# A change to a kernel

A Trainium2 kernel in raw Bass. Each change is traced through the code before it is run; then its result is given, and at the end why.

## The inputs

From the reference program:

~~~python
D_MODEL = 1024
BATCH = 1
SEQ = 256
DEPTH = 2
HEAD_DIM = 64
N_HEADS_A = D_MODEL // (2 * HEAD_DIM)
N_HEADS_B = D_MODEL // (2 * HEAD_DIM)
N_HEADS_C = D_MODEL // (2 * HEAD_DIM)
A_WIDTH = N_HEADS_A * HEAD_DIM
B_WIDTH = N_HEADS_B * HEAD_DIM
HYB_IN = 3 * A_WIDTH + 3 * B_WIDTH + N_HEADS_B
DIFF_QK = 2 * N_HEADS_C * HEAD_DIM
DIFF_V = N_HEADS_C * 2 * HEAD_DIM
D_FF = 2816
CONV_WIDTH = 3
ROPE_THETA = 10000.0
DILATED_PATTERNS = ((128, 1), (512, 4), (2048, 16))
BLOCK_Q = 128
NORM_EPS = 1e-6
SUBLN_EPS = 1e-5
N_EVEN = (DEPTH + 1) // 2
N_ODD = DEPTH // 2
CHUNK = 64
Q_BLOCK = 128
EPS = 1e-6
A_HEADS = 8
A_NOPE = 64
A_ROPE = 32
A_VDIM = 64
A_QLORA = 256
A_KVLORA = 128
B_HEADS = 4
B_DIM = 64
POOL_WINDOWS = (2, 4, 8, 16)
POOL_CH = 64
A_WIDTH_2 = A_HEADS * A_VDIM
B_WIDTH_2 = B_HEADS * B_DIM
C_WIDTH = len(POOL_WINDOWS) * POOL_CH
D_MIX = A_WIDTH_2 + B_WIDTH_2 + C_WIDTH
A_IN = A_QLORA + A_KVLORA + A_ROPE
B_IN = 3 * B_WIDTH_2
D_IN = A_IN + B_IN + C_WIDTH
def setup_inputs(seed=0):
    out = dict(first_inputs(seed))
    for name, value in second_inputs(seed + 1).items():
        if name != "x":
            out[name + "_2"] = value
    return out
def setup_inputs(seed=0):
    import zlib
    import numpy as np
    out = dict(_drawn_inputs(seed))
    spreads = {}
    factors = {'q_norm_g_2': 5.3,
     'kv_norm_g_2': 3.049,
     'final_g_2': 21.821,
     'pool_scale_2': 2.824,
     'b_group_2': 15.222}
    for name, (base, spread) in spreads.items():
        noise = np.random.default_rng([zlib.crc32(name.encode()), seed]).standard_normal(out[name].shape)
        drawn = base * np.exp(spread * noise) if base else spread * noise
        out[name] = __import__('jax').numpy.asarray(drawn.astype(out[name].dtype))
    for name, factor in factors.items():
        out[name] = (out[name] * factor).astype(out[name].dtype)
    return out
~~~

## The kernel

This version passes the check below. Parts that the changes do not touch are left out, as marked.

~~~python
import math
import numpy as np
import concourse.bass as bass
from concourse import mybir
from contextlib import ExitStack
F32 = mybir.dt.float32
F32R = mybir.dt.float32r
ALU = mybir.AluOpType
ACT = mybir.ActivationFunctionType
AX = mybir.AxisListType
P = 128
S = 256
NT = S // P
D = 1024
KT = D // P
# ... lines 16 to 21 left out
EG = NE // NG
# ... lines 23 to 35 left out
C_HYB = 1
C_HYB_OUT = C_HYB + 12
C_FFN = [C_HYB_OUT + 4, 0]
C_DIFF = C_FFN[0] + 3 * NFB
C_DIFF_OUT = C_DIFF + 12
# ... lines 41 to 47 left out
S_LAYER = [C_LAYER[0], C_LAYER[0] + C_MOE]
# ... lines 49 to 51 left out
CAP = 64
NPAIR = NE // 2
# ... lines 54 to 80 left out
    at, out = 0, {}
# ... lines 82 to 85 left out
SMALL, SMALL_N = _columns([
# ... lines 87 to 89 left out
CONST, CONST_N = _columns([
    ("ident", P), ("ones", P), ("minus_half", 16), ("upper", P), ("dilated", 384), ("causal", 384), ("chunked", 384),
    ("strict", 384), ("cos_q", NT * HD), ("sin_q", NT * HD), ("cos_k", NT * HD), ("sin_k", NT * HD),
    ("cos_m", NT * 32), ("sin_m", NT * 32), ("pool", 4 * 384), ("iota", 8), ("iota64", 8),
    ("inv_c", 4),
    ("before", P), ("slot", P), ("chunk_of", 24)])
MLA_BANKS = (2, 0)
# ... lines 97 to 107 stand in the diff
def build(nc, x, stream, router, small, const, fgain, out):
    es = ExitStack()
    with es:
        def sb(name, shape, dt=F32):
            return es.enter_context(nc.sbuf_tensor(name, shape, dt))
# ... lines 113 to 120 left out
        tok = sb("tok", [P, NT, D])
        xh_at = -(-nc.sbuf_base // 32) * 32
        xh = sb("x_high", [P, KT, S], F32R)
        xl = sb("x_low", [P, KT, S], F32R)
# ... lines 125 to 143 left out
        den = sb("den", [P, 16, NT])
        rden = sb("rden", [P, 16, NT])
# ... lines 146 to 169 left out
        gain_sub = sb("gain_sub", [P, 1])
        lamb = sb("lam", [P, 8])
# ... lines 172 to 209 left out
        router_wh, router_wl = (sb(f"router_{n}", [P, KT * (NG + NE)], F32R) for n in ("high", "low"))
# ... lines 211 to 213 left out
        B = [es.enter_context(nc.psum_tensor(f"bank{i}", [P, 512], F32)) for i in range(8)]
# ... lines 215 to 219 left out
        ssq_ready, rstd_ready, tok_ready = map(sem, ("ssq_ready", "rstd_ready", "tok_ready"))
        pool_step = sem("pool_step")
        t_done, t_high, t_low = map(sem, ("t_done", "t_high_ready", "t_low_ready"))
        h_ready, bank_done = sem("h_ready"), sem("bank_done")
        dve_step, act_step = sem("dve_step"), sem("act_step")
# ... lines 225 to 227 left out
        s_done, nm_ready, p_ready, p_tr, pT_ready, pv_done, o_done = map(sem, (
# ... lines 229 to 235 left out
        head_normed = sem("heads_normed")
# ... lines 237 to 258 left out
        def cs(name, a=0, b=None):
            lo, hi = CONST[name]
            return con[:, lo + a:hi if b is None else lo + b]
        def ps(name, a=0, b=None):
            lo, hi = SMALL[name]
            return sml[:, lo + a:hi if b is None else lo + b]
        ident = cs("ident")
        @block.sync
        def _(sync):
# ... lines 268 to 320 left out
            for l in range(LAYERS):
                last = S_LAYER[l] + C_MOE - 1
# ... lines 323 to 332 left out
        def _(pool):
            step = [0]
            def link(ins):
                step[0] += 1
                ins.then_inc(pool_step, 1)
                pool.wait_ge(pool_step, step[0])
# ... lines 339 to 352 left out
            for j in range(8):
                pool.wait_ge(hss_ready, j + 1)
                cols = slice(2 * j, 2 * j + 2)
                link(nc.gpsimd.tensor_scalar(msq[:, cols], hss[:, cols], 1.0 / P, SUB_EPS, ALU.mult, ALU.add))
                nc.gpsimd.tensor_tensor(hrs[:, cols], msq[:, cols], cs("minus_half", 0, 2), ALU.pow).then_inc(hrs_ready, 1)
                if j < 7:
                    pool.wait_ge(hrs_ready, j + 1)
                    o = tok[:, :, j * P:(j + 1) * P]
                    nc.gpsimd.tensor_tensor(o, o, hrs[:, cols].unsqueeze(2).broadcast_to([P, NT, P]), ALU.mult)\
                        .then_inc(head_normed, 1)
            rms(True)
            rms()
            for l in range(LAYERS):
# ... lines 366 to 371 left out
                link(nc.gpsimd.tensor_scalar(msq[:, 4:8], msq[:, 0:4], 1.0, EPS, ALU.mult, ALU.add))
# ... lines 373 to 375 left out
                with pool.If(pool.value_load(route_i[0:1, 0:1], min_val=0, max_val=1)):
                    for e in range(NE):
                        pool.wait_ge(over_turn[l], 3 + 12 * e if e else 1)
                        for j, c in enumerate((expert_up(l, e), expert_up(l, e) + 1, expert_down(l, e))):
# ... lines 380 to 382 left out
        def _(act):
            step = [0]
            norm = [0]
            def link(ins):
                step[0] += 1
                ins.then_inc(act_step, 1)
                act.wait_ge(act_step, step[0])
            def split(c, off=0):
# ... lines 391 to 396 left out
                for half in range(2):
                    cols = slice(half * n, half * n + n)
                    act.wait_ge(half_in[u][half], (off + c // RING) * 16 + 16)
                    nc.scalar.activation(wh[:, u, cols], raw[:, u, cols], ACT.Copy).then_inc(w_high, 1)
            def rms(additions, by_half=False):
                for i, (t, half) in enumerate(HALVES[by_half]):
                    if additions:
                        act.wait_ge(h_ready, 4 * (additions - 1) + i + 1)
                    elif half == 0:
                        act.wait_ge(x_in[t], 16)
# ... lines 407 to 420 stand in the diff
                for t in range(NT):
                    act.wait_ge(qk_tr, 2 * n + t + 1)
                    nc.scalar.activation(dst[0:rows, tile:tile + 4, t * P:(t + 1) * P],
                                         B[6 + t][0:rows, :].rearrange("p (a s) -> p a s", a=4), ACT.Copy)\
                        .then_inc(qkT_ready, 1)
            def copy_v(c, banks, at, src=None):
                act.wait_ge(chunk_used, c + 1)
                for t in range(NT):
                    nc.scalar.activation(v[:, t, at:at + 512], B[banks + t][:, :], ACT.Copy).then_inc(v_ready, 1)
            def softmaxes(first, heads, between=None):
                for a in heads:
                    if a >= 2:
                        act.wait_ge(p_tr, first + a - 1)
                    for t, lo, hi in ((0, 0, 128), (1, 128, 384)):
                        act.wait_ge(nm_ready, 2 * (first + a) + t + 1)
                        ins = nc.scalar.activation(pr[:, a % 2, lo:hi], sm[:, a % 2, lo:hi], ACT.Exp,
                                                   bias=nmax[:, a, t:t + 1], scale=-1.0,
                                                   accum_out=den[:, a, t:t + 1])
                    ins.then_inc(p_ready, 1)
                    if between is not None:
                        between(a)
            def head_squares(a):
                if a % 2 and a >= 3:
                    j = (a - 3) // 2
                    act.wait_ge(o_done, 16 + 2 * j + 2)
                    for t in range(NT):
                        ins = nc.scalar.activation(gate[:, t, j % 2 * P:(j % 2 + 1) * P],
                                                   tok[:, t, j * P:(j + 1) * P], ACT.Square,
# ... lines 449 to 465 left out
            def glu(l):
                c0 = C_FFN[l]
                nc_b, nc_w = SMALL["conv_b"][0] + l * FT, SMALL["conv_w"][0] + l * 3 * FT
                def tile(f, fi, u, c, off, lookahead):
# ... lines 470 to 474 left out
                    nc.scalar.activation(conv[:, u, :], B[4 + u][:, 0:S], ACT.Identity, bias=bcol,
                                         scale=wcol).then_inc(conv_init, 1)
# ... lines 477 to 480 left out
                def high_part(fi, u, buf, free):
                    act.wait_ge(hid_ready, fi + 1)
                    if free is not None:
                        act.wait_ge(chunk_used, free)
                    nc.scalar.activation(gh[:, buf, u, :], hid[:, u, :], ACT.Copy).then_inc(g_high, 1)
# ... lines 486 to 503 left out
            def moe(l):
# ... lines 505 to 512 left out
                def spread_copy(q):
                    act.wait_ge(spread_done, q0 + q + 1)
                    turned = B[1 if q else 2][:, 0:NT * (P + 2 * NE)].rearrange("p (t n) -> p t n", t=NT)
                    nc.scalar.activation(spread[:, q % 3, :, :], turned[:, :, 0:P], ACT.Copy).then_inc(spread_ready, 1)
# ... lines 517 to 521 left out
                for p in range(NPAIR):
# ... lines 523 to 530 left out
                    nc.scalar.activation(hidT[:, :, :], B[0][:, 0:2 * P].rearrange("p (k s) -> p k s", k=2), ACT.Copy)\
# ... lines 532 to 534 left out
                    for half in range(2 * (p % 2)):
# ... lines 536 to 539 left out
                        nc.scalar.activation(ys_high[:, half * 512:(half + 1) * 512], B[2 + half][:, :], ACT.Copy)\
# ... lines 541 to 543 left out
                with act.If(overflow):
                    turn_is = over_turn[l]
                    act.wait_ge(turn_is, 2)
                    for k in range(KT):
                        ins = nc.scalar.activation(xg[0][:, k, :], B[k // 2][:, (k % 2) * S:(k % 2 + 1) * S], ACT.Copy,
                                                   scale=ps("norm2_g", l * KT + k, l * KT + k + 1))
                    ins.then_inc(turn_is, 1)
                    with act.Fori(0, NE) as e:
                        for t in range(NT):
# ... lines 553 to 555 left out
                            nc.scalar.activation(hidT[:, :, :], B[1][:, 0:2 * P].rearrange("p (k s) -> p k s", k=2), ACT.Copy)\
# ... lines 557 to 564 left out
            high(T_L0, xh, lambda k: ps("attn_g", k, k + 1), 0)
# ... lines 566 to 575 left out
            high(T_L0O, xh, one, C_HYB_OUT)
            plain(C_HYB_OUT, 3)
            rms(1, True)
            high(T_F0, xh, lambda k: ps("ffn_g", k, k + 1), C_FFN[0])
            split(C_FFN[0] - 1 + AHEAD)
            glu(0)
            rms(2)
            high(T_L1, xh, lambda k: ps("attn_g", KT + k, KT + k + 1), C_DIFF)
            act.wait_ge(lam_sum, 1)
# ... lines 585 to 592 stand in the diff
            split(C_FFN[1] - 1 + AHEAD)
            glu(1)
            rms(4)
            for l in range(LAYERS):
                c0 = S_LAYER[l]
                rms(5 + 2 * l)
                high(t_layer(l, 0), xh, lambda k: ps("norm1_g", l * KT + k, l * KT + k + 1), c0)
                plain(c0, 2)
                act.wait_ge(chunk_used, c0 + 2)
                for t in range(NT):
                    for j, (a, b) in enumerate(((0, 256), (256, 384))):
# ... lines 604 to 607 left out
                high(t_layer(l, 1), ch, lambda k: ps("c_g", l * 3 + k, l * 3 + k + 1), c0)
# ... lines 609 to 612 left out
                def stick(function, first, n, ready, done, x, **kw):
                    for i in range(first, first + n):
                        act.wait_ge(ready, 4 * l + i + 1)
                        nc.scalar.activation(x[:, i, :], x[:, i, :], function, **kw).then_inc(done, 1)
                def mla_plain(i, at, with_v):
# ... lines 618 to 620 left out
                    for t in range(NT):
                        src = B[first + t][:, 0:512 if with_v else 384].rearrange("p (a d) -> p a d", a=4)
                        if with_v:
                            nc.scalar.activation(v[:, t, 256 * (i % 2):256 * (i % 2) + 256].rearrange("p (a d) -> p a d", a=4),
                                                 src[:, :, HD:2 * HD], ACT.Copy).then_inc(v_ready, 1)
                        nc.scalar.activation(mla_tok[i % 2][:, t, :].rearrange("p (a d) -> p a d", a=4)[:, :, 0:HD],
                                             src[:, :, 0:HD], ACT.Copy).then_inc(mla_q_copied, 1)
# ... lines 628 to 640 left out
                def other_mixers(a):
                    if a == 2:
                        act.wait_ge(pool_d, l + 1)
                        for j in range(2):
                            ins = nc.scalar.activation(dT[:, 2 * j:2 * j + 2, :],
                                                       B[6 + j][0:HD, :].rearrange("p (g s) -> p g s", g=2), ACT.Copy)
# ... lines 647 to 650 left out
                high(t_layer(l, 2), xh, one, c0 + C_OUT2)
# ... lines 652 to 654 left out
                nc.scalar.activation(router_wh[:, :], router_raw, ACT.Copy).then_inc(router_high, 1)
                plain(c0 + C_OUT2, 2)
                rms(6 + 2 * l, True)
                high(t_layer(l, 3), xh, lambda k: ps("norm2_g", l * KT + k, l * KT + k + 1), c0 + C_MOE)
                for t in range(NT):
                    nc.scalar.activation(tok_high[:, t, :], tok[:, t, :], ACT.Copy).then_inc(tok_high_ready, 1)
# ... lines 661 to 665 left out
        def _(dve):
            step = [0]
            tt, ts, stt = nc.vector.tensor_tensor, nc.vector.tensor_scalar, nc.vector.scalar_tensor_tensor
            def link(ins):
                step[0] += 1
                ins.then_inc(dve_step, 1)
                dve.wait_ge(dve_step, step[0])
# ... lines 673 to 683 left out
                    split(c + AHEAD)
            def normed(n):
                dve.wait_ge(rstd_ready, 2 * n + 1)
                ts(tok[:, 0, :], h[:, 0, :], rstd[:, 0:1], None, ALU.mult).then_inc(tok_ready, 1)
                dve.wait_ge(rstd_ready, 2 * n + 2)
# ... lines 689 to 699 stand in the diff
            def rope(n, c, banks, cos, sin):
                dve.wait_ge(chunk_used, c + 1)
                for t in range(NT):
                    src = B[banks + t][:, :].rearrange("p (a d) -> p a d", a=8)
                    co = cs(cos, t * HD, (t + 1) * HD).unsqueeze(1).broadcast_to([P, 8, HD])
# ... lines 705 to 712 left out
                    tt(qk_tok[:, t, :], rope_a[:, t, :], rope_b[:, t, :], ALU.add).then_inc(qk_tok_ready, 1)
            def scaled(n, c, banks, parts):
                dve.wait_ge(chunk_used, c + 1)
                for t in range(NT):
                    dve.wait_ge(qk_tr, 2 * (n - 1) + t + 1)
                    for a, b, f in parts:
                        ins = ts(qk_tok[:, t, a:b], B[banks + t][:, a:b], f, None, ALU.mult)
                    ins.then_inc(qk_tok_ready, 1)
            def attention(first, n, masks, scale, dv, diff, between=None, score_bank=0, turned_bank=6, score_banks=2):
                def scores(a):
                    dve.wait_ge(s_done, first + a + 1)
                    if a >= 2:
                        dve.wait_ge(p_ready, first + a - 1)
                    for t, lo, hi in ((0, 0, 128), (1, 128, 384)):
                        nc.vector.tensor_tensor_reduce(
                            sm[:, a % 2, lo:hi], B[score_bank + a % score_banks][:, lo:hi], masks(a)[:, lo:hi], -scale, 3e38,
# ... lines 729 to 744 stand in the diff
                    dve.wait_ge(dve_step, scale_step[a])
                    dve.wait_ge(pv_done, first + a + 1)
                    z = B[4 + a // 2 % 2][:, 0:4 * dv]
                    if not diff:
                        r = rden[:, a - 1:a + 1, :].rearrange("p j t -> p t j").unsqueeze(3).broadcast_to([P, NT, 2, dv])
                        o = tok[:, :, (a - 1) * dv:(a + 1) * dv].rearrange("p t (j d) -> p t j d", j=2)
                        tt(o, z.rearrange("p (t j d) -> p t j d", t=NT, j=2), r, ALU.mult).then_inc(o_done, 2)
                        return
                    r = rden[:, a - 1:a + 1, :].unsqueeze(3).broadcast_to([P, 2, NT, dv])
                    both = conv.rearrange("p j (t d) -> p j t d", t=NT)
# ... lines 755 to 761 stand in the diff
                    scores(1)
                def rest():
                    probs(0)
# ... lines 765 to 773 stand in the diff
                return start, rest
            def last_head_norm():
                dve.wait_ge(hrs_ready, 8)
                for t in range(NT):
                    o = tok[:, t, 7 * P:8 * P]
                    ins = ts(o, o, hrs[:, 14 + t:15 + t], None, ALU.mult)
                dve.wait_ge(head_normed, 7)
                ins.then_inc(tok_ready, 2)
            banks_read = [0]
            def add_bank(t, half, c):
                if c is None:
                    banks_read[0] += 1
                    dve.wait_ge(bank_done, banks_read[0])
# ... lines 787 to 789 left out
                tt(h[:, t, cols], h[:, t, cols], B[2 * half + t][:, :], ALU.add).then_inc(h_ready, 1)
            def out_projection(c0, more=True):
                split(c0 + AHEAD)
                split(c0 + 1 + AHEAD)
                for half in range(2):
                    add_bank(0, half, None)
                    add_bank(1, half, c0 + 2 * half + 1)
                    if half == 0 and more:
                        split(c0 + 2 + AHEAD)
            def glu(l):
                c0 = C_FFN[l]
                cw = SMALL["conv_w"][0] + l * 3 * FT
                def tile(f, fi, u, buf):
# ... lines 803 to 805 left out
                    stt(conv[:, u, 1:S], B[4 + u][:, 0:S - 1], w1, conv[:, u, 1:S], ALU.mult, ALU.add)\
                        .then_inc(conv_ready, 1)
                    dve.wait_ge(conv_ready, fi * 2 + 1)
                    stt(conv[:, u, 2:S], B[4 + u][:, 0:S - 2], w0, conv[:, u, 2:S], ALU.mult, ALU.add)\
# ... lines 810 to 831 left out
            def route(l):
# ... lines 833 to 845 left out
                def token_low(t):
                    dve.wait_ge(tok_high_ready, NT * l + t + 1)
                    tt(tok_low[:, t, :], tok[:, t, :], tok_high[:, t, :].bitcast(F32), ALU.subtract).then_inc(tok_low_ready, 1)
# ... lines 849 to 852 left out
                ts(rT, B[0][0:n, 0:S], bias, None, ALU.add).then_inc(r_biased, 1)
# ... lines 854 to 869 left out
                both = rw[:, 10:18:7, 0:NT * EG].rearrange("p j (t e x) -> p t e j x", t=NT, x=2)
# ... lines 871 to 902 left out
            def moe(l):
                p0, q0 = l * NPAIR, l * NQUAD
                def slots_odd(g, j, bank):
                    dve.wait_ge(gx_done, 4 * (l * NG + g) + j + 1)
                    gain = ps("norm2_g", l * KT + 2 * j, l * KT + 2 * j + 2).unsqueeze(2).broadcast_to([P, 2, 4 * CAP])
# ... lines 908 to 917 left out
                def add():
# ... lines 919 to 935 left out
                for p in range(NPAIR):
# ... lines 937 to 939 left out
                    stt(m_hidden[:, :], m_gate[:, :], comb[:, p:p + 1], B[0][:, DE:2 * DE], ALU.mult, ALU.mult).then_inc(m_hid, 1)
# ... lines 941 to 969 left out
            def gained(n, ready):
                dve.wait_ge(fg_in, 16 * ready)
                for t in range(NT):
                    dve.wait_ge(rstd_ready, 2 * n + t + 1)
                    stt(h[:, t, :], h[:, t, :], rstd[:, t:t + 1], fg[:, :], ALU.mult, ALU.mult).then_inc(h_ready, 2)
# ... lines 975 to 988 left out
            ts(gain_sub[:, :], ps("subln"), 1.0 - LAM_INIT, None, ALU.mult).then_inc(lam_sum, 1)
            dve.wait_ge(const_in, 16)
            dve.wait_ge(f_z, 1)
            stt(f_w[1], f_w[0], -1.0, f_w[0], ALU.mult, ALU.min).then_inc(f_neg, 1)
            link(ts(f_w[4], f_w[0], -1.0, 0.0, ALU.mult, ALU.max))
            dve.wait_ge(f_ln, 1)
            dve.wait_ge(f_neg, 1)
            link(tt(f_w[5], f_w[4], f_w[3], ALU.add))
            link(nc.vector.memset(f_w[2], 1.0))
            nc.vector.tensor_tensor_scan(f_w[4], f_w[2], f_w[5], 0.0, ALU.mult, ALU.add)\
                .then_inc(negc_ready, 1)
            def forget_masks(first):
                for i in range(first, first + 4):
# ... lines 1002 to 1004 left out
                    tt(forget_mask[i][:, 0:P], rows[:, 0:P], cs("causal", 0, P), ALU.add)
                    tt(forget_mask[i][:, P:384], rows, cs("causal", P, 384), ALU.add).then_inc(fmask_ready, 1)
            def projections(c0, qk_first, kinds, start, between=None):
                for g in range(6):
# ... lines 1009 to 1013 left out
                    if between is not None and g in (2, 3):
# ... lines 1015 to 1029 left out
            nc.vector.engine_nop().then_inc(tok_ready, 2)
            low(T_L0O, xl, xh, one)
            out_projection(C_HYB_OUT)
            normed(1)
            low(T_F0, xl, xh, lambda k: ps("ffn_g", k, k + 1))
            split(C_FFN[0] - 1 + AHEAD)
            glu(0)
            normed(2)
            low(T_L1, xl, xh, lambda k: ps("attn_g", KT + k, KT + k + 1))
            dve.wait_ge(lam_exp, 1)
            link(tt(lamb[:, 5:6], lamb[:, 3:4], lamb[:, 2:3], ALU.subtract))
            link(ts(lamb[:, 6:7], lamb[:, 5:6], -LAM_INIT, None, ALU.add))
# ... lines 1042 to 1049 stand in the diff
            split(C_FFN[1] - 1 + AHEAD)
            glu(1)
            gained(4, 1)
            for l in range(LAYERS):
                c0 = S_LAYER[l]
# ... lines 1055 to 1060 left out
                low(t_layer(l, 0), xl, xh, lambda k: ps("norm1_g", l * KT + k, l * KT + k + 1))
                plain(c0, 4)
                dve.wait_ge(c_rstd_ready, l + 1)
                for t in range(NT):
                    ts(c_tok[:, t, 0:256], B[t][:, 0:256], crs[:, 2 * t:2 * t + 1], None, ALU.mult)
                    ts(c_tok[:, t, 256:384], B[t][:, 256:384], crs[:, 2 * t + 1:2 * t + 2], None, ALU.mult)
# ... lines 1067 to 1070 left out
                    tt(kr_tok[:, t, :], rope_a[:, t, 0:32], rope_b[:, t, 0:32], ALU.add).then_inc(c_tok_ready, 1)
                scaled(n, c0 + 3, 2, [(0, 256, HD ** -0.5), (256, 512, 1.0)])
                low(t_layer(l, 1), cl, ch, lambda k: ps("c_g", l * 3 + k, l * 3 + k + 1))
                def stick_masked(first):
                    for i in range(first, first + 2):
                        dve.wait_ge(z_done, 4 * l + i + 1)
                        link(tt(zm[:, i, :], B[4 + i % 2][:, 0:384], cs("strict"), ALU.add))
                        stt(sw[:, i, :], zm[:, i, :], -1.0, zm[:, i, :], ALU.mult, ALU.min).then_inc(na_ready, 1)
                def mla_rotated(i):
                    first = MLA_BANKS[i]
                    for t in range(NT):
# ... lines 1082 to 1090 left out
                        tt(mla_tok[i][:, t, :].rearrange("p (a d) -> p a d", a=4)[:, :, 64:96], a, b, ALU.add)\
# ... lines 1092 to 1108 left out
                for i in range(4):
                    dve.wait_ge(ln_ready, 4 * l + i + 1)
                    stt(sw[:, i, :], zm[:, i, :], 0.0, sw[:, i, :], ALU.max, ALU.add).then_inc(sp_ready, 1)
# ... lines 1112 to 1115 left out
                def other_outputs(a):
                    if a == 6:
                        dve.wait_ge(pool_y, l + 1)
                        scale = ps("pool_scale", l * 256, l * 256 + 256).unsqueeze(1).broadcast_to([P, NT, 256])
# ... lines 1120 to 1125 left out
                nc.vector.engine_nop().then_inc(tok_ready, 2)
# ... lines 1127 to 1137 left out
        def _(pe):
# ... lines 1139 to 1145 left out
            def group(c0, n, banks, width, q=None, done=None):
                kt = KT // n
                for j in range(n):
                    u = (c0 + j) % RING
                    for t in range(NT):
                        for kk in range(kt):
                            k = j * kt + kk
                            if t == 0 and kk % (kt // 2) == 0:
                                low_half(c0 + j, kk // (kt // 2))
                            if q is not None and t == 0:
                                pe.wait_ge(t_low, T_BASE[q] + k + 1)
                            ins = product(banks[t], xh[:, k, t * P:(t + 1) * P], xl[:, k, t * P:(t + 1) * P],
                                          wh[:, u, kk * width:(kk + 1) * width], wl[:, u, kk * width:(kk + 1) * width],
                                          k == 0, k == KT - 1)
                        if done is not None and j == n - 1 and t < NT - 1:
                            ins.then_inc(done, 1)
                    ins.then_inc(chunk_used, 1)
                    yield j
            def narrow(high, low, width, o, q):
                for k in range(KT):
                    lo = k * width
                    pe.wait_ge(t_low, T_BASE[q] + k + 1)
                    ins = product(o[0:width, 0:S], high[:, lo:lo + width], low[:, lo:lo + width], xh[:, k, :], xl[:, k, :],
                                  k == 0, k == KT - 1)
                return ins
            def run(steps):
                for _ in steps:
                    pass
            def normed_transposes(q):
                n = toks[0]
                toks[0] += 3
                pe.wait_ge(tok_ready, n + 1)
                for t in range(NT):
                    for b in range(4):
                        if t and b % 2 == 0:
                            pe.wait_ge(tok_ready, n + 2 + b // 2)
                        first = 4 * (b // 2) + b % 2
                        for k in (first, first + 2):
                            at = t_place(k)[1] * S + t * P
                            ins = nc.tensor.transpose(B[4 + b][:, at:at + P], tok[:, t, k * P:(k + 1) * P], ident)
                        if t:
                            ins.then_inc(t_done, 1)
            def transposes(q, src, need, nk=KT, sem=None):
                pe.wait_ge(tok_ready if sem is None else sem, need)
                for b in range(T_BANKS[q]):
                    for k in (k for k in range(nk) if t_place(k)[0] == b):
                        for t in range(NT):
# ... lines 1193 to 1198 stand in the diff
                for t in range(NT):
                    pe.wait_ge(qk_tok_ready, 2 * n + t + 1)
                    if n:
                        pe.wait_ge(qkT_ready, 2 * (n - 1) + t + 1)
                    for j in range(4):
                        ins = nc.tensor.transpose(B[6 + t][0:width, j * P:(j + 1) * P],
                                                  src[:, t, j * width:(j + 1) * width], ident)
                    ins.then_inc(qk_tr, 1)
            def forget_rows(first):
# ... lines 1208 to 1211 left out
                for i in range(first, first + 4):
                    row = ident[0:8, i:i + 1].broadcast_to([8, P])
# ... lines 1214 to 1216 left out
            def projections(c0, n0, q, start, between=None):
                for g in range(6):
# ... lines 1219 to 1225 left out
                    for j in group(c0 + 2 * g, 2, [B[b][:, :], B[b + 1][:, :]], 512, q if g == 0 else None):
                        if j == 0 and 1 <= g <= 4:
                            qk_transposes(n0 + g - 1)
                        if j == 0 and g in (2, 3) and between is not None:
# ... lines 1230 to 1234 left out
            def attention(first, n, operands, v_of, dv, diff=False, between=None, score_bank=0, turned_bank=6, by_pair=False):
                def pair_scores(a):
                    if a >= 4:
                        pe.wait_ge(nm_ready, 2 * (first + a - 2))
                    for lo, hi, t in ((0, 128, 0), (128, 384, 1)):
                        for h in (a, a + 1):
                            q, k = operands(h)
                            ins = mm(B[h % 4][:, lo:hi], q[:, t * P:(t + 1) * P], k[:, 0:hi - lo], start=True, stop=True)
                            if t:
                                ins.then_inc(s_done, 1)
                def scores(a):
# ... lines 1246 to 1249 left out
                    for lo, hi, t in ((0, 128, 0), (128, 384, 1)):
                        ins = mm(o[:, lo:hi], q[:, t * P:(t + 1) * P], k[:, 0:hi - lo], start=True, stop=True)
                    ins.then_inc(s_done, 1)
                def turn(a):
# ... lines 1254 to 1256 left out
                    for j in range(3):
                        ins = nc.tensor.transpose(B[turned_bank + a % 2][:, j * P:(j + 1) * P], pr[:, a % 2, j * P:(j + 1) * P], ident)
                    ins.then_inc(p_tr, 1)
                def values(a):
                    pe.wait_ge(pT_ready, first + a + 1)
                    if a >= 4 and a % 2 == 0:
                        pe.wait_ge(o_done, first + a - 2)
                    j = a % 2
                    z0, z1 = (B[4 + a // 2 % 2][:, i * dv:(i + 1) * dv] for i in ((2 * j, 2 * j + 1) if diff else (j, 2 + j)))
# ... lines 1266 to 1275 left out
                def rest():
# ... lines 1277 to 1279 left out
                    for a in range(n):
# ... lines 1281 to 1283 left out
                        elif a + 2 < n:
                            scores(a + 2)
                        if between is not None:
                            between(a)
                        if a + 1 < n:
# ... lines 1289 to 1298 stand in the diff
                    for half in range(2):
                        for k in range(2):
                            if t == 0 and half == 0:
                                low_half(c, k, off)
                            lo = k * D + half * 512
                            ins = product(B[2 * half + t][:, :], gh[:, buf, k, t * P:(t + 1) * P],
                                          gl[:, buf, k, t * P:(t + 1) * P], wh[:, u, lo:lo + 512], wl[:, u, lo:lo + 512],
                                          first and k == 0, last and k == 1, skip_group_check=True)
                        if last and not (t and half):
                            ins.then_inc(bank_done, 1)
                ins.then_inc(chunk_used, 1)
            def glu(l):
                c0 = C_FFN[l]
                f0 = l * FT
                def up(fi, u, c, off, q=None):
                    if u is not None and (not isinstance(off, int) or c >= c0 + 2):
                        pe.wait_ge(hid_ready, fi - 1)
                    s = c % RING
                    for g in range(2):
                        for k in range(KT):
# ... lines 1319 to 1321 left out
                            if q is not None and g == 0:
                                pe.wait_ge(t_low, T_BASE[q] + max(k, 2) + 1)
                            ins = product(B[4 + u][:, g * S:(g + 1) * S], wh[:, s, lo:lo + P], wl[:, s, lo:lo + P],
                                          xh[:, k, :], xl[:, k, :], k == 0, k == KT - 1)
# ... lines 1326 to 1341 left out
            def moe(l):
# ... lines 1343 to 1397 left out
                def down(p):
# ... lines 1399 to 1405 left out
                    last = p == NPAIR - 1
# ... lines 1407 to 1464 left out
                with pe.If(overflow):
# ... lines 1466 to 1477 left out
                    with pe.Fori(0, NE) as e:
                        pe.wait_ge(over_in[l], e * 48 + 48)
                        for t in range(NT):
# ... lines 1481 to 1487 left out
                            for k in range(2):
                                ins = nc.tensor.transpose(B[1][:, k * P:(k + 1) * P], m_hidden[:, k * P:(k + 1) * P], ident)
# ... lines 1490 to 1499 left out
            toks = [0]
            def tokens_ready():
                toks[0] += 2
                return toks[0]
# ... lines 1504 to 1507 left out
                r = (a % 2) * HD
                return qT[r:r + HD, a // 2, :], kT[r:r + HD, a // 2, :]
            start, rest = attention(0, 16, head_rows, lambda a, t: v[:, t, a * HD:(a + 1) * HD], HD, by_pair=True)
            projections(C_HYB, 0, None, start, forget_rows)
# ... lines 1512 to 1519 stand in the diff
            start, rest = attention(16, 16, head_rows, lambda a, t: v[:, t, (a // 2) * P:(a // 2 + 1) * P], P, True, by_pair=True)
# ... lines 1521 to 1528 stand in the diff
                c0 = S_LAYER[l]
                n = 8 + 5 * l
                vr = 8 + 6 * l
                normed_transposes(t_layer(l, 0))
                run(group(c0, 2, [B[0][:, 0:G0W], B[1][:, 0:G0W]], G0W, t_layer(l, 0)))
                run(group(c0 + 2, 2, [B[2][:, :], B[3][:, :]], G1W))
                pe.wait_ge(c_tok_ready, 2 * l + 2)
                for j in group(c0 + 4, 2, [B[0][:, :], B[1][:, :]], G2W):
# ... lines 1537 to 1650 left out
def _constants():
    f = np.float32
    con = np.zeros((P, CONST_N), f)
    def put(name, a):
        lo, hi = CONST[name]
# ... lines 1656 to 1664 left out
    count = sum(((lag >= 0) & (lag % d == 0) & (lag <= w)).astype(np.int64) for w, d in ((128, 1), (512, 4), (2048, 16)))
# ... lines 1666 to 1700 left out
def _stream(a):
    out = np.zeros((NCHUNK, P, CH), np.float32)
    def tiles(w):
# ... lines 1704 to 1708 left out
        for lo, hi in groups:
# ... lines 1710 to 1724 left out
    for l in range(LAYERS):
# ... lines 1726 to 1731 left out
        c0 = C_LAYER[l]
# ... lines 1733 to 1736 left out
        for e in range(NE):
            gate, up, down = (a[k][l, e // EG, e % EG] for k in ("w_gate_2", "w_up_2", "w_down_2"))
            both = np.concatenate([tiles(gate), tiles(up)], axis=2)
# ... lines 1740 to 1747 left out
def _small(a):
    small = np.zeros((P, SMALL_N), np.float32)
    def put(name, part):
        lo, hi = SMALL[name]
# ... lines 1752 to 1785 left out
~~~

## The check

Each version is built for the chip and then run in the instruction-level simulator with its race detector on. The run must end, and the outputs must be finite and agree with the reference within bounds. A version can fail by a data race, a semaphore race, a deadlock, NaN or inf, wrong values, a read of memory that it has not written, or a refusal by the build. The simulator fills memory that was never written with NaN and refuses most reads of bytes that still belong to an earlier tile. The race detector takes semaphore waits and drains, with what follows from them, as order. Queue order serves between TensorE's matmuls and transposes, except in the row-tile case below; on another engine it does not order a compute instruction's write after an earlier compute instruction's read, whatever the distance. It also counts as data races, when nothing orders them, two engines on one PSUM bank and 32-partition quadrant, reads included; two matmuls from different row tiles of one tiling mode into one bank and quadrant; and two Pool instructions in which different Q7 cores both read or both write the same 16 partitions, the cores being counted from each operand's start partition. A wait on an engine's compute instruction covers its earlier compute instructions. Most reads of SBUF or PSUM bytes last written under another tensor's name are refused, padding included.

## Change 1, to the kernel above

~~~diff
--- before.py
+++ after.py
@@ -97,11 +97,16 @@
 CONST_HEAD = CONST["minus_half"][1]
 T_TILES = [8, 8, 8, 8, 8, 8] + [8, 3, 8, 8] * LAYERS
 T_BASE = [sum(T_TILES[:q]) for q in range(len(T_TILES) + 1)]
-T_BANKS = [2 * (n // 3) for n in T_TILES]
+T_BY_TILE = (1, 4)
+T_BANKS = [5 if q in T_BY_TILE else 2 * (n // 3) for q, n in enumerate(T_TILES)]
 T_BANK_BASE = [sum(T_BANKS[:q]) for q in range(len(T_BANKS) + 1)]
 HALVES = {False: [(0, 0), (0, 1), (1, 0), (1, 1)], True: [(0, 0), (1, 0), (0, 1), (1, 1)]}
 def t_place(k):
     return 2 * (k // 4) + k % 2, k % 4 // 2
+def t_bank(q, b):
+    return (4, 6, 7, 2)[b] if q in T_BY_TILE else 4 + b
+def t_event(q, k):
+    return T_BANK_BASE[q] + (5 if q in T_BY_TILE and k == 7 else t_place(k)[0] + 1)
 T_L0, T_L0O, T_F0, T_L1, T_L1O, T_F1 = range(6)
 def t_layer(l, j):
     return 6 + 4 * l + j
@@ -407,14 +412,14 @@
                     cols = slice(half * 512, half * 512 + 512)
                     nc.scalar.activation(tok[:, t, cols], h[:, t, cols], ACT.Square, scale=float(D) ** -0.5,
                                          accum_out=ssq[:, t, half:half + 1]).then_inc(ssq_ready, 1)
-            def high(q, dst, gain, free):
+            def high(q, dst, gain, free, tiles=None):
                 act.wait_ge(chunk_used, free) if free else None
-                for k in range(T_TILES[q]):
+                for k in range(T_TILES[q]) if tiles is None else tiles:
                     b, at = t_place(k)
-                    act.wait_ge(t_done, T_BANK_BASE[q] + b + 1)
+                    act.wait_ge(t_done, t_event(q, k))
                     if at:
                         act.wait_ge(t_low, T_BASE[q] + k - 1)
-                    nc.scalar.activation(dst[:, k, :], B[4 + b][:, at * S:at * S + S], ACT.Copy, scale=gain(k)).then_inc(t_high, 1)
+                    nc.scalar.activation(dst[:, k, :], B[t_bank(q, b)][:, at * S:at * S + S], ACT.Copy, scale=gain(k)).then_inc(t_high, 1)
             def one(k):
                 return cs("ones", 0, 1)
             def qkT_copy(n, dst, tile, rows=P):
@@ -585,8 +590,9 @@
             nc.scalar.activation(lamb[:, 2:4], lamb[:, 0:2], ACT.Exp).then_inc(lam_exp, 1)
             projections(C_DIFF, 4, 16)
             softmaxes(16, range(2, 16), head_squares)
+            high(T_L1O, xh, lambda k: gain_sub[:, 0:1], C_DIFF_OUT, range(2))
             head_squares(17)
-            high(T_L1O, xh, lambda k: gain_sub[:, 0:1], C_DIFF_OUT)
+            high(T_L1O, xh, lambda k: gain_sub[:, 0:1], 0, range(2, 8))
             plain(C_DIFF_OUT, 3)
             rms(3, True)
             high(T_F1, xh, lambda k: ps("ffn_g", KT + k, KT + k + 1), C_FFN[1])
@@ -689,11 +695,11 @@
                 for half in range(2):
                     cols = slice(half * 512, half * 512 + 512)
                     ts(tok[:, 1, cols], h[:, 1, cols], rstd[:, 1:2], None, ALU.mult).then_inc(tok_ready, 1)
-            def low(q, dst, hi, gain):
-                for k in range(T_TILES[q]):
+            def low(q, dst, hi, gain, tiles=None):
+                for k in range(T_TILES[q]) if tiles is None else tiles:
                     b, at = t_place(k)
                     dve.wait_ge(t_high, T_BASE[q] + k + 1)
-                    stt(dst[:, k, :], B[4 + b][:, at * S:at * S + S], gain(k), hi[:, k, :].bitcast(F32),
+                    stt(dst[:, k, :], B[t_bank(q, b)][:, at * S:at * S + S], gain(k), hi[:, k, :].bitcast(F32),
                         ALU.mult, ALU.subtract).then_inc(t_low, 1)
             def one(k):
                 return cs("ones", 0, 1)
@@ -729,16 +735,13 @@
                             ALU.add, ALU.min, nmax[:, a, t:t + 1]).then_inc(nm_ready, 1)
                 def probs(a):
                     dve.wait_ge(p_tr, first + a + 1)
-                    step[0] += 1
-                    nc.vector.reciprocal(rden[:, a, :], den[:, a, :]).then_inc(dve_step, 1)
+                    if a % 2:
+                        step[0] += 1
+                        nc.vector.reciprocal(rden[:, a - 1:a + 1, :], den[:, a - 1:a + 1, :]).then_inc(dve_step, 1)
+                        scale_step[a] = step[0]
                     if a >= 2:
                         dve.wait_ge(pv_done, first + a - 1)
                     nc.vector.tensor_copy(prT[:, a % 2, :], B[turned_bank + a % 2][:, 0:384]).then_inc(pT_ready, 1)
-                    if diff and a % 2:
-                        dve.wait_ge(dve_step, step[0])
-                        step[0] += 1
-                        ts(rden[:, a, :], rden[:, a, :], lamb[:, 6:7], None, ALU.mult).then_inc(dve_step, 1)
-                    scale_step[a] = step[0]
                 def outputs(a):
                     if a % 2 == 0:
                         return
@@ -755,7 +758,8 @@
                     step[0] += 1
                     tt(both, z.rearrange("p (j t d) -> p j t d", j=2, t=NT), r, ALU.mult).then_inc(dve_step, 1)
                     dve.wait_ge(dve_step, step[0])
-                    tt(tok[:, :, a // 2 * dv:(a // 2 + 1) * dv], both[:, 0], both[:, 1], ALU.add).then_inc(o_done, 2)
+                    stt(tok[:, :, a // 2 * dv:(a // 2 + 1) * dv], both[:, 1], lamb[:, 6:7], both[:, 0], ALU.mult, ALU.add)\
+                        .then_inc(o_done, 2)
                 scale_step = {}
                 def start():
                     scores(0)
@@ -765,9 +769,9 @@
                     for a in range(n):
                         if a + 2 < n:
                             scores(a + 2)
+                        outputs(a)
                         if a + 1 < n:
                             probs(a + 1)
-                        outputs(a)
                         if between is not None:
                             between(a)
                     dve.wait_ge(o_done, first + n)
@@ -1042,8 +1046,9 @@
             start, rest = attention(16, 16, lambda a: cs("causal"), 1.0, P, True, None, 0, 6, 4)
             projections(C_DIFF, 4, kinds1, start)
             rest()
+            low(T_L1O, xl, xh, lambda k: gain_sub[:, 0:1], range(5))
             last_head_norm()
-            low(T_L1O, xl, xh, lambda k: gain_sub[:, 0:1])
+            low(T_L1O, xl, xh, lambda k: gain_sub[:, 0:1], range(5, 8))
             out_projection(C_DIFF_OUT)
             normed(3)
             low(T_F1, xl, xh, lambda k: ps("ffn_g", KT + k, KT + k + 1))
@@ -1193,6 +1198,21 @@
                             at = t_place(k)[1] * S + t * P
                             ins = nc.tensor.transpose(B[4 + b][:, at:at + P], src[:, t, k * P:(k + 1) * P], ident)
                     ins.then_inc(t_done, 1)
+            def tile_transposes(q, done, counts):
+                for b in range(4):
+                    if b % 2 == 0:
+                        pe.wait_ge(done, counts[b // 2])
+                    for k in (k for k in range(7) if t_place(k)[0] == b):
+                        for t in range(NT):
+                            at = t_place(k)[1] * S + t * P
+                            ins = nc.tensor.transpose(B[t_bank(q, b)][:, at:at + P], tok[:, t, k * P:(k + 1) * P], ident)
+                    ins.then_inc(t_done, 1)
+            def last_tile(q, done, count):
+                pe.wait_ge(done, count)
+                pe.wait_ge(t_low, T_BASE[q] + 6)
+                for t in range(NT):
+                    ins = nc.tensor.transpose(B[t_bank(q, 3)][:, S + t * P:S + (t + 1) * P], tok[:, t, 7 * P:8 * P], ident)
+                ins.then_inc(t_done, 1)
             def ready(q):
                 pe.wait_ge(t_low, T_BASE[q + 1])
             def qk_transposes(n, width=P, src=qk_tok):
@@ -1289,10 +1309,12 @@
                             turn(a + 1)
                         values(a)
                 return start, rest
-            def out_projection(c0, q):
+            def out_projection(c0, q, last=None, count=None):
                 for half in range(2):
-                    run(group(c0 + 2 * half, 2, [B[2 * half][:, :], B[2 * half + 1][:, :]], 512, None if half else q,
-                              bank_done))
+                    for j in group(c0 + 2 * half, 2, [B[2 * half][:, :], B[2 * half + 1][:, :]], 512, None if half else q,
+                                   bank_done):
+                        if last is not None and half == 0 and j == 0:
+                            last_tile(q, last, count)
             def down(c, off, buf, last, first=False):
                 u = c % RING
                 for t in range(NT):
@@ -1512,8 +1534,9 @@
             pe.wait_ge(v_ready, 4)
             rest()
             pe.wait_ge(const_in, 16)
-            transposes(T_L0O, tok, tokens_ready())
-            out_projection(C_HYB_OUT, T_L0O)
+            tokens_ready()
+            tile_transposes(T_L0O, o_done, (8, 14))
+            out_projection(C_HYB_OUT, T_L0O, o_done, 16)
             normed_transposes(T_F0)
             glu(0)
             normed_transposes(T_L1)
@@ -1521,8 +1544,9 @@
             projections(C_DIFF, 4, T_L1, start)
             pe.wait_ge(v_ready, 8)
             rest()
-            transposes(T_L1O, tok, tokens_ready())
-            out_projection(C_DIFF_OUT, T_L1O)
+            tokens_ready()
+            tile_transposes(T_L1O, head_normed, (4, 7))
+            out_projection(C_DIFF_OUT, T_L1O, tok_ready, toks[0])
             normed_transposes(T_F1)
             glu(1)
             for l in range(LAYERS):
~~~

### Trace

1. Hunks in order.
- Constants: `T_BANKS` becomes 5 for q=1 and q=4. `t_bank` maps b=0..3 to banks 4, 6, 7, 2 there. `t_event` gives tile 7 the fifth event.
- ACT `high`: takes a tile list, uses `t_event` and `t_bank`.
- ACT layer 1: tiles 0-1 of T_L1O move before `head_squares(17)`; the rest follow with free=0.
- DVE `low`: takes a tile list, uses `t_bank`.
- `probs`: one reciprocal per pair into `rden`; the lambda scaling is removed.
- `outputs`: the final add becomes `stt` with `lamb[:, 6:7]`.
- `rest`: `outputs(a)` now precedes `probs(a+1)`.
- DVE layer 1: `low` is split around `last_head_norm`.
- PE: `tile_transposes`, `last_tile`, a changed `out_projection`, and changed call sites using `o_done` (8,14)/16 and `head_normed` (4,7)/`tok_ready`.

2. Event counts. `t_place` gives 0:(0,0), 1:(1,0), 2:(0,1), 3:(1,1), 4:(2,0), 5:(3,0), 6:(2,1), 7:(3,1). `tile_transposes` increments `t_done` after b=0 (tiles 0,2), b=1 (1,3), b=2 (4,6) and b=3 (5 only): four. `last_tile` adds one, so five, matching `T_BANKS`. Tile 5 waits for base+4 and tile 7 for base+5. For other q, `normed_transposes` gives four and `t_event` reduces to the old expression, so later bases agree.

3. Token counts. `tokens_ready()` still adds 2 per call. DVE still adds 2 by `engine_nop` or `last_head_norm`. The next `normed_transposes` reads the same `toks[0]`. In layer 1 `toks[0]` is evaluated after the addition, so `last_tile` waits for the head norm itself.

4. Bank 4 at the first new transpose. `values(12)` and `values(13)` fill bank 4 (4 + 6%2); `outputs(13)` reads it. The wait `o_done` >= 8 alone would not cover that read. Does anything? `values(14)` waits `pT_ready` first+15, from `probs(14)`. With the new order, DVE issues `outputs(13)` and then `probs(14)` in iteration 13, so that wait covers the read. The check lets a wait cover an engine's earlier instructions. The same holds in layer 1.

5. Other banks. Bank 6: the copy of `probs(14)`, covered by the same wait. Bank 7: the copy of `probs(15)`, `pT_ready` first+16, waited in `values(15)`. Bank 2: head 14's scores, read in DVE iteration 12; banks 0 and 1 hold heads 12 and 13, read earlier; bank 3 holds head 15, read in iteration 13 before `outputs(13)`. All precede `probs(14)`. Bank 5 may still be read by `outputs(15)`, but no new transpose or projection uses bank 5. `normed_transposes` writes it after `last_tile` waited for `o_done` 16 or `tok_ready`. Half-array score matmuls on banks 0-3 are ordered through these DVE reads, not only by PE queue order.

6. ACT against DVE in a bank. High 2 waits t_low base+1, so low 0 has left bank 4. High 3 waits +2, high 6 waits +5, high 7 waits +6. Each low waits for its own high. Does `last_tile` write bank 2 while tile 5 is being read? `pe.wait_ge(t_low, T_BASE[q] + 6)` requires low 5, which required high 5. Then j=1 of half 0 waits t_low base+8 before half 1 starts in banks 2 and 3. The transposes in bank 2 disturb no open group: the open groups are in banks 0 and 1, and `first_mm` bits are per bank by the Trainium skill's page "PSUM — Partial Sum Buffer".

7. Token data. In layer 0, `o_done` 8 means pairs 0-3, that is tiles 0-3; 14 means tiles 0-6; 16 means tile 7. In layer 1, `head_normed` 4 means Pool has scaled tiles 0-3, and 7 means 0-6. Tile 7 is scaled by DVE in a disjoint column range. Later overwrites of `tok` by `rms` and `normed` follow `h_ready` and `bank_done`, whose first increment in PE order is after `last_tile`.

8. Deadlock question in layer 1. `softmaxes(..., head_squares)` covers a up to 15, so j=0..6: seven `hss_ready` and seven `head_normed` without `head_squares(17)`. PE therefore passes both waits. ACT high 0 and 1 need only events 1 and 2. `head_squares(17)` needs `o_done` 32, which DVE reaches in `rest` with no help from those highs. DVE low 0-1 proceed; low 2-4 need highs issued after `head_squares(17)`. Then `last_head_norm` waits `hrs_ready` 8, fed by that call. Low 5 and 6 follow. `last_tile` sees t_low base+6, high 7 sees event 5, low 7 follows. The chain closes.

9. Between them PE runs j=0 of chunk c0, needing tiles 0-3 and the chunk's split weights. High 7 now depends on that. `out_projection` splits c0+AHEAD onward, so c0 was split earlier for AHEAD of at least 1; AHEAD's line is left out, but its use points that way.

10. Deadlock question for the swap. `outputs(a)` waits for `values(a)`, which follows `turn(a+1)` on PE. `turn(a+1)` needs exp(a+1), from `scores(a+1)` in DVE iteration a-1. `values(a)` needs `pT_ready` from `probs(a)`, also iteration a-1. A pair-score wait up to a+2 is already served. Trip 1: scores(3), outputs(1), probs(2). Middle trip 7: scores(9), outputs(7), probs(8). Last trip 15: outputs(15) only. No wait on `probs(a+1)` appears. The later MLA attention uses the same order; PE's `between(a)` already stood before `turn(a+1)`, on which the old `probs(a+1)` waited. Its hidden body is not judged.

11. `o_done` now covers less: it no longer implies `probs(a+1)`. Does `turn(a)` lose cover on its bank? `values(a-2)` earlier on PE waited for `pT_ready` of `probs(a-2)`, the last reader, so it stays covered.

12. `rden`. At odd a, `p_tr` first+a+1 implies exp of a-1 and a, so both `den` pairs exist. `scale_step[1]` is set by `probs(1)` in iteration 0, before `outputs(1)`. Even a returns early. The write of `both` in `outputs(3)` follows the read in `outputs(1)`: queue order would not serve, but the wait on `scale_step[3]`, incremented after `outputs(1)`, does. Between the layers `dve.wait_ge(o_done, first + n)` orders reuse of `rden`.

13. Values. Formerly the odd head's reciprocal was multiplied by lambda; now `both[:, 1]*lamb + both[:, 0]` is the same apart from rounding. `lamb[:, 6:7]` is linked before attention. Operands are SBUF fp32 of shape [P, NT, dv] starting at partition 0: legal.

14. `xh` and `xl`. The first T_L1O call keeps `chunk_used` C_DIFF_OUT, so projections have finished with `xh`; `xl` follows through `t_high`. The second call's free=0 skips a wait already made. Something may share `xh_at`, and its line is left out. `outputs(15)` (bank 5, `rden`, `conv`, `tok`) and the squares into `gate` can overlap the earlier writes. `conv` is used by glu beside `xh`, so sharing is unlikely.

15. Forecast: nothing found fails. The riskiest new access is the transpose into bank 4 under an `o_done` wait of only 8; the `pT_ready` wait in `values(14)`, together with `outputs(a)` before `probs(a + 1)`, closes it. Remaining doubt lies in left-out aliases and MLA side work. The version is expected to pass.

Verdict before the run: it passes the check (chance of passing: 86 in 100).

### Result

The version passed the check. It also gave the right result on a Trainium2 chip.

## Why change 1 passed

A near version failed with a data race:

~~~text
PsumBankConflict: PSUM bank conflict (core 0): DVE READ(bank5) and the earlier PE WRITE(bank5) both use PSUM bank 5, partitions 0-31, and nothing orders them: the earlier instruction is PE instruction #504 and engine DVE is only synchronized with PE instructions through #496.
Prior Instruction I-6215 :  PE Matmult out=[dt.float32@bank5_set+384:[[512, 128], [1, 128]]] in=[dt.float32@const_sb_set:[[4412, 128], [1, 128]], dt.float32@tok_set+1408:[[2048, 128], [1, 128]]] start_tensor_calc=True stop_tensor_calc=True is_transpose=True tile_size=(128, 128) tile_position=(0, 0)  update:S[t_done]++1
[cut]
~~~

From that version to this one:

~~~diff
--- before.py
+++ after.py
@@ -104,4 +104,6 @@
 def t_place(k):
     return 2 * (k // 4) + k % 2, k % 4 // 2
+def t_bank(q, b):
+    return (4, 6, 7, 2)[b] if q in T_BY_TILE else 4 + b
 def t_event(q, k):
     return T_BANK_BASE[q] + (5 if q in T_BY_TILE and k == 7 else t_place(k)[0] + 1)
@@ -418,5 +420,5 @@
                     if at:
                         act.wait_ge(t_low, T_BASE[q] + k - 1)
-                    nc.scalar.activation(dst[:, k, :], B[4 + b][:, at * S:at * S + S], ACT.Copy, scale=gain(k)).then_inc(t_high, 1)
+                    nc.scalar.activation(dst[:, k, :], B[t_bank(q, b)][:, at * S:at * S + S], ACT.Copy, scale=gain(k)).then_inc(t_high, 1)
             def one(k):
                 return cs("ones", 0, 1)
@@ -698,5 +700,5 @@
                     b, at = t_place(k)
                     dve.wait_ge(t_high, T_BASE[q] + k + 1)
-                    stt(dst[:, k, :], B[4 + b][:, at * S:at * S + S], gain(k), hi[:, k, :].bitcast(F32),
+                    stt(dst[:, k, :], B[t_bank(q, b)][:, at * S:at * S + S], gain(k), hi[:, k, :].bitcast(F32),
                         ALU.mult, ALU.subtract).then_inc(t_low, 1)
             def one(k):
@@ -1204,5 +1206,5 @@
                         for t in range(NT):
                             at = t_place(k)[1] * S + t * P
-                            ins = nc.tensor.transpose(B[4 + b][:, at:at + P], tok[:, t, k * P:(k + 1) * P], ident)
+                            ins = nc.tensor.transpose(B[t_bank(q, b)][:, at:at + P], tok[:, t, k * P:(k + 1) * P], ident)
                     ins.then_inc(t_done, 1)
             def last_tile(q, done, count):
@@ -1210,5 +1212,5 @@
                 pe.wait_ge(t_low, T_BASE[q] + 6)
                 for t in range(NT):
-                    ins = nc.tensor.transpose(B[7][:, S + t * P:S + (t + 1) * P], tok[:, t, 7 * P:8 * P], ident)
+                    ins = nc.tensor.transpose(B[t_bank(q, 3)][:, S + t * P:S + (t + 1) * P], tok[:, t, 7 * P:8 * P], ident)
                 ins.then_inc(t_done, 1)
             def ready(q):
~~~

The change starts transposing while the last pair of heads is still finishing. `tile_transposes(T_L0O, o_done, (8, 14))` is reached right after `values(15)`, and `outputs(15)` on VectorE may still be reading bank 5 (4 + 7 % 2). `o_done` 8 and 14 say nothing of that read. What keeps it right is `(4, 6, 7, 2)[b] if q in T_BY_TILE`: the early transposes go to banks 4, 6, 7 and 2, never 5. The last readers of those four banks are the copies in `probs(14)` (bank 6) and `probs(15)` (bank 7) themselves or come before them, and `values(14)` and `values(15)` wait for those copies through `pT_ready`. For bank 4, `outputs(13)` comes before `probs(15)` in the old order of `rest` as well as the new, and `values(15)` waits for `probs(15)`; the swap only lets the wait in `values(14)` cover that read already.

The near version wrote `B[4 + b]`. Its message names a transpose into bank 5 at offset 384 from `tok` offset 1408: tile 3, t = 1, b = 1 (1024 + 384). It is the eighth transpose (four for b = 0, four for b = 1), so #496 is likely the last matmul of `values(15)`, exactly what VectorE's `pv_done` wait covers. The VectorE read is likely the one in `outputs(15)`; the message does not print it. The deciding rule, stated by the check and by the Trainium skill's page "PSUM — Partial Sum Buffer", is that two engines on one bank and quadrant must be ordered, whatever the columns.

The trace in hindsight. The forecast was right. Step 5 decided it, finding that `outputs(15)` may still read bank 5 and that no new transpose uses it; step 4 closed bank 4. Step 2 is false in "For other q, `normed_transposes` gives four": the three-tile entries have `T_BANKS` 2 * (3 // 3) = 2, so two events; only the eight-tile ones give four. Step 9 guessed that AHEAD is at least 1, and step 14 rested on left-out aliases of `xh_at`. The simulator pass settles both for the checker, along with the unseen MLA side work; the chip run gave the right result too.

To carry over. When PE work is moved ahead of the end of an attention loop, list for each target PSUM bank the last reader on another engine and the wait that covers it. A semaphore that proves the source data ready need not prove the destination bank free.
